# A change to a kernel

A Trainium2 kernel in raw Bass. Each change is traced through the code before it is run; then its result is given, and at the end why.

## The inputs

From the reference program:

~~~python
D_MODEL = 1024
BATCH = 1
SEQ = 256
DEPTH = 1
CHUNK = 64
Q_BLOCK = 128
RMS_EPS = 1e-6
ROPE_THETA = 10000.0
MAX_STREAM_OFFSET_CHUNKS = 512
DA_HEADS = 8
DA_HEAD_DIM = 64
DA_QK_WIDTH = DA_HEADS * 2 * DA_HEAD_DIM
DA_V_DIM = 2 * DA_HEAD_DIM
DA_V_WIDTH = DA_HEADS * DA_V_DIM
MLA_HEADS = 8
MLA_Q_RANK = 384
MLA_KV_RANK = 256
MLA_NOPE_DIM = 128
MLA_ROPE_DIM = 64
MLA_V_DIM = 128
MLA_QK_DIM = MLA_NOPE_DIM + MLA_ROPE_DIM
MLA_V_WIDTH = MLA_HEADS * MLA_V_DIM
IN_SPLITS = (DA_QK_WIDTH, DA_QK_WIDTH, DA_V_WIDTH, MLA_Q_RANK, MLA_KV_RANK, MLA_ROPE_DIM,
             D_MODEL, D_MODEL)
IN_COLS = sum(IN_SPLITS)
D_FF = ((8 * D_MODEL // 3 + 255) // 256) * 256
RET_HEADS = 8
RET_QK_DIM = 64
RET_V_DIM = 128
DSA_HEADS = 8
DSA_HEAD_DIM = 64
DSA_KV_LATENT = 128
IDX_HEADS = 8
IDX_DIM = 64
IDX_TOPK = 256
N_BUCKETS = 32
MAX_DISTANCE = 128
N_GROUPS = 4
EXPERTS_PER_GROUP = 4
N_EXPERTS = N_GROUPS * EXPERTS_PER_GROUP
EXPERT_FF = 256
EXPERT_TOPK = 2
MOE_BLOCK = 4096
def setup_inputs(seed=0):
    out = dict(first_inputs(seed))
    for name, value in second_inputs(seed + 1).items():
        if name != "x":
            out[name + "_2"] = value
    return out
def setup_inputs(seed=0):
    import zlib
    import numpy as np
    out = dict(_drawn_inputs(seed))
    spreads = {}
    factors = {'q_a_norm': 6.802,
     'kv_a_norm': 4.676,
     'b_ada_2': 8.0,
     'norm_mix_g_2': 5.597,
     'ret_gn_g_2': 8.0,
     'dsa_kv_norm_g_2': 8.0,
     'rel_bias_2': 6.849,
     'b_gate_2': 8.0,
     'norm_ffn_g_2': 5.275,
     'b_group_router_2': 8.0,
     'b_expert_router_2': 8.0}
    for name, (base, spread) in spreads.items():
        noise = np.random.default_rng([zlib.crc32(name.encode()), seed]).standard_normal(out[name].shape)
        drawn = base * np.exp(spread * noise) if base else spread * noise
        out[name] = __import__('jax').numpy.asarray(drawn.astype(out[name].dtype))
    for name, factor in factors.items():
        out[name] = (out[name] * factor).astype(out[name].dtype)
    return out
~~~

## The kernel

This version passes the check below. Parts that the changes do not touch are left out, as marked.

~~~python
from contextlib import ExitStack
import numpy as np
import concourse.bass as bass
from concourse import mybir
F32 = mybir.dt.float32
F32R = mybir.dt.float32r
I32 = mybir.dt.int32
ALU = mybir.AluOpType
ACT = mybir.ActivationFunctionType
AX = mybir.AxisListType
P = 128
D = 1024
S = 256
NT = S // P
DK = D // P
CHUNK = 64
HEADS = 8
W = 512
# ... lines 19 to 24 left out
EPS = 1e-6
# ... lines 26 to 45 left out
TWO_PI_PARTS = (6.28125, 0.0019350051879882812, 3.01991598819e-07)
ROUND = 12582912.0
SM_DA, SM_CQ, SM_CKV, SM_LT, SM_B, SM_END = 0, 128, 512, 768, 896, 916
# ... lines 49 to 55 stand in the diff
JOB_NAMES = [j[0] for j in JOBS]
DA_FILL = [(1, 1, 1)] * 5 + [(1, 2, 1), (0, 0, 1)] + [(0, 1, 1)] * 3
MLA_FILL = [1] * (HEADS + 2)
IDX_FILL = [1] * 5 + [0] * 3
RET_FILL = [1] * 9
# ... lines 61 to 69 left out
def shape_constants():
# ... lines 71 to 91 left out
    x[:, X_BEFORE:X_BEFORE + P] = np.triu(np.ones((P, P), np.float32), 1)
# ... lines 93 to 105 left out
    order = [(f"in{n}", DK, "act") for n in (0, 1, 2, 3, 6, 7, 4, 5, 8, 9, 10)]
# ... lines 107 to 118 left out
    for name, nk, engine in order:
# ... lines 120 to 130 left out
def plan_turns():
    order = [(f"x1.{g}", "dve") for g in range(4)]
# ... lines 133 to 154 left out
    order += [(f"x2.{g}", "dve") for g in range(4)]
    order += [(f"ffn{e}", "dve") for e in range(N_FFN)]
    order += [("ad4", "act"), ("ad5", "act")]
# ... lines 158 to 164 stand in the diff
            order += [(f"re.{g}", "dve") for g in range(4)]
        if 1 <= h <= HEADS:
            order.append((f"dsp{h - 1}", "act"))
# ... lines 168 to 175 left out
    for number, (name, engine) in enumerate(order):
# ... lines 177 to 230 left out
        self.engine, self.done, self.n = engine, done, 0
# ... lines 232 to 239 left out
def two_blocks(nc, ins, consts, one_hot_d, small_d, lambda_d, router_d, rel_rows, out):
    ctx = ExitStack()
    with ctx:
# ... lines 243 to 261 left out
        ones = sb("ones", [P, 1])
        gain_col = sb("gain_col", [P, DK])
        mod = sb("mod", [P, 6 * D])
        rows = sb("rows", [P, 4, D])
# ... lines 266 to 285 left out
        rows_r = rounded("rows", [P, 4, D])
        mod_r = rounded("mod", [P, 4, D])
        arena_r = rounded("arena", [P, N_ARENA])
        probs_r = rounded("probs", [P, 3, S])
        lin = psum("lin", [P, 4, W])
# ... lines 291 to 313 left out
        gate1 = mod[:, 2 * D:6 * D].rearrange("p (t n) -> p t n", t=NT)
# ... lines 315 to 317 left out
        idq_t = mod[:, 0:2 * D].rearrange("p (g n) -> p g n", g=8)
# ... lines 319 to 321 left out
        early_slots = [rows[:, r, :] for r in (0, 2, 3)]
# ... lines 323 to 336 left out
        y_slots = [lin[:, 1, :], turn[:, 1, :]]
        y_first = [mod[:, 4 * D:5 * D], rows[:, 0, :]]
# ... lines 339 to 347 left out
        def raw_tiles(u, n=1):
            return slots(u, n, raw, rows, mod[:, 0:4 * D].rearrange("p (s n) -> p s n", s=4),
# ... lines 350 to 359 left out
        def columns_bank(number, g):
            return lin[:, 2 * (number % 2) + g, 0:S] if g < 2 else sco[:, g - 2, 0:S]
        act_s, _ = carve(4096, NT, EW)
        hid, _ = carve(4608, NT, EW)
        y_bank = [[lin[:, 2, :], lin[:, 3, :]], [sco[:, 0, :], sco[:, 1, :]]]
# ... lines 365 to 373 left out
        jobs = {}
        at, n_act, n_dve = ss_at, 0, 0
        for name, width, eps, n, tokens in JOBS:
            if name.startswith("ret"):
                n_dve += 1
            else:
# ... lines 380 to 385 stand in the diff
        route_y, route_x, r_eq4 = st("route", 8, 2), st("route", 14, 8), member[:, 0:8]
        def ss(name, a):
            return stat[:, jobs[name][1] + a:jobs[name][1] + a + 1]
        def rstd(name, t):
            if name not in jobs:
                name, t = f"{name}.{t}", 0
            at = jobs[name][1] + jobs[name][4] + t
# ... lines 393 to 403 left out
        rows_in = [sem(f"rows{r}_landed") for r in range(3)]
# ... lines 405 to 409 left out
        ada_done = sem("ada_products_accumulated")
        shift_summed = sem("shift_and_scale_summed")
        shift_out = sem("shift_and_scale_copied")
        early_summed = sem("early_rows_summed")
        early_out = sem("early_rows_copied")
# ... lines 415 to 426 left out
        sq_act = sem("squares_by_act")
# ... lines 428 to 436 left out
        x_ready = sem("residual_updated")
# ... lines 438 to 464 left out
        first_rows = sem("sums_of_first_token_block")
# ... lines 466 to 485 left out
        dve_step = sem("dve_step")
# ... lines 487 to 517 left out
        def _(sp):
# ... lines 519 to 621 left out
            sp.dma_start(rows[0:DK, 0, 0:P], ins["ln_mix_pre"].rearrange("a (k p) -> (a k) p", p=P))\
# ... lines 623 to 630 left out
            def load_early(n):
# ... lines 632 to 635 left out
                if n >= 3:
                    sp.wait_ge(ada_done, n - 2)
# ... lines 638 to 646 left out
            sp.dma_start(rows[:, 1, :], row_source("ln_mix_post")).then_inc(rows_in[1], 16)
            load("wo0")
            sp.wait_ge(ada_done, 2 * DK)
            sp.dma_start(rows[:, 2, :], row_source("ln_ffn_pre")).then_inc(rows_in[2], 16)
            sp.dma_start(rows[:, 3, :], row_source("ln_ffn_post")).then_inc(rows_in[2], 16)
# ... lines 652 to 660 left out
            sp.dma_start(rows[:, 2:4, :].rearrange("p a n -> p (a n)"), gate_src).then_inc(rows_in[2], 16)
# ... lines 662 to 664 left out
            sp.dma_start(rows[:, 0, :], row_source("norm_ffn_g_2")).then_inc(rows_in[0], 16)
            sp.dma_start(rows[:, 1, :], row_source("norm_final_g_2")).then_inc(rows_in[1], 16)
# ... lines 667 to 674 left out
        def rotate(engine, step, temp, v, cos, sin, nsin, groups, out=None):
# ... lines 676 to 685 left out
        def _(pool):
            step = Counted(pool, pool_step)
            step(pool.memset(st("neg_half"), -0.5))
            pool.memset(ones[:, :], 1.0).then_inc(mod_clear, 1)
            def clear_rows(n, c):
                pool.memset(mod[:, c], 0.0).then_inc(mod_clear, 1)
                pool.wait_ge(mod_clear, n)
                pool.dma_start(mod[0:1, c], ins["b_ada_2"][:, c]).then_inc(bias_in, 16)
# ... lines 694 to 711 left out
            def norm_job(name):
                number, at, width, eps, n, n_act, n_dve, tokens = jobs[name]
# ... lines 714 to 731 left out
            pool.tensor_scalar(st("half_r"), stat[:, jobs["x1"][1] + 2:jobs["x1"][1] + 4], 0.5, None, ALU.mult)\
# ... lines 733 to 754 left out
            def ada_early(n):
# ... lines 756 to 759 left out
                if k:
                    pool.wait_ge(ada_done, n)
                acc = mod[:, half * D:(half + 1) * D]
                step(pool.tensor_scalar(early_slots[n % 3], early_slots[n % 3], c_col[:, k:k + 1], None, ALU.mult))
                pool.tensor_tensor(acc, acc, early_slots[n % 3], ALU.add).then_inc(ada_done, 1)
# ... lines 765 to 774 left out
            pool.dma_start(rows[:, 0, :], row_source("norm_mix_g_2")).then_inc(pool_rows_in[0], 16)
            pool.dma_start(rows[:, 1, :], row_source("ret_gn_g_2")).then_inc(pool_rows_in[1], 16)
            with pool.Fori(0, 4) as i:
                for k in range(DK):
                    pool.wait_ge(ada_done, i * DK + (2 * DK + k - 3))
                    pool.dma_start(ada_slots[k % 4], ada_source(k, bass.ds(i * D + 2 * D, D)))\
                        .then_inc(ada_in[k % 4], 16)
            norm_jobs("ffn.0", "u.1")
            pool.wait_ge(x_ready, 2 * NT)
# ... lines 784 to 797 left out
            for n in range(HEADS):
                norm_job(f"ret{n}")
                at = jobs[f"ret{n}"][1]
# ... lines 801 to 815 left out
        def _(act):
# ... lines 817 to 819 left out
            def split(u, shift=0, looped=False):
                if u >= U_MOE:
# ... lines 822 to 828 left out
                    act.activation(hi_tiles(u, n), raw_tiles(u, n), ACT.Copy).then_inc(hi_ready, n)
# ... lines 830 to 834 left out
                act.activation(w_hi[:, s, :], raw[:, s, :], ACT.Copy).then_inc(hi_ready, 1)
# ... lines 836 to 839 left out
            def fill(n, until=None):
                end = unit_at[0] + n if until is None else BLOCKS[until][1] + BLOCKS[until][2]
                while unit_at[0] < end:
                    split_to(unit_at[0] + LEAD + 1)
                    unit_at[0] += 1
                    for name in BLOCK_NAMES:
                        if BLOCKS[name][1] + BLOCKS[name][2] == unit_at[0]:
                            if BLOCKS[name][3] == "act":
                                evacuate(name)
                        if name in ("gt0", "gt1", "gt2") and sum(BLOCKS[name][1:3]) + 2 == unit_at[0]:
                            gate_tanh(name)
            def evacuate(name):
# ... lines 852 to 856 left out
                if name in ("jn6", "jn7"):
                    at = 4 if n == 6 else 0
                    for g in range(4):
                        i = act.activation(idq_t[:, at + g, :], columns_bank(number, g), ACT.Copy)
                    i.then_inc(evac["act"], 1)
                    return
                if name == "jn8":
                    for t in range(NT):
                        act.activation(zz[:, t, DKV:DKV + P], lin[:, bank + t, 0:P], ACT.Copy)
                        i = act.activation(zz[:, t, IN2_W - P:IN2_W], lin[:, bank + t, P:2 * P], ACT.Copy)
                    i.then_inc(evac["act"], 1)
                    return
                for t in range(NT):
                    if kind == "in" and n >= 8:
                        c = (n - 8) * W
                        i = act.activation(gate1[:, t, c:c + W], lin[:, bank + t, :], ACT.Tanh,
                                           scale=st("half_r", t, 1))
                    elif kind == "in" and n < 6:
                        i = act.activation(qkv[:, t, n * W:(n + 1) * W], lin[:, bank + t, :], ACT.Copy,
                                           scale=rstd("x1", t))
                    elif kind == "in":
                        c, w = (n - 6) * W, IN1[n][1]
                        i = act.activation(lat[:, t, c:c + w], lin[:, bank + t, 0:w], ACT.Copy, scale=rstd("x1", t))
                    elif kind == "ukv":
                        i = act.activation(kvb[t][:, n * W:(n + 1) * W], lin[:, bank + t, :], ACT.Copy)
                    elif kind == "uq":
                        i = act.activation(qb[:, t, n * W:(n + 1) * W], lin[:, bank + t, :], ACT.Copy)
                    else:
                        w = LOADS[name][2]
                        i = act.activation(zz[:, t, n * W:n * W + w], lin[:, bank + t, 0:w], ACT.Copy)
# ... lines 887 to 892 left out
            def block_loop(first, pairs, target, scale=lambda t: 1.0, start=None):
                number, u0, units, _, _ = BLOCKS[first]
                assert u0 + LEAD <= split_at[0] <= u0 + 4 and unit_at[0] == u0
                def pair(i, looped):
                    for j in range(2):
# ... lines 898 to 906 left out
                        for t in range(NT):
                            e = act.activation(target[:, t, bass.ds(i * (2 * W) + j * W, W)],
                                               lin[:, bank + t, :], ACT.Copy, scale=scale(t))
# ... lines 910 to 917 left out
            def turned_hi(name, hi, k0, nk):
                act.wait_ge(turned, TURNS[name][0] + 1)
                src = bank_of(name)[:, 0:nk * S].rearrange("p (k n) -> p k n", k=nk)
                act.activation(hi[:, k0:k0 + nk, :], src, ACT.Copy).then_inc(turn_hi, 1)
            def rows_hi(label, t, scale=1.0):
                for g in (2 * t, 2 * t + 1):
                    act.wait_ge(turned, TURNS[f"{label}.{g}"][0] + 1)
                    act.activation(a_hi[:, 4 * (g % 2):4 * (g % 2) + 4, t * P:(t + 1) * P],
                                   bank_of(f"{label}.{g}").rearrange("p (k n) -> p k n", k=4), ACT.Copy, scale=scale)\
                        .then_inc(turn_hi, 1)
            def turned_copy(name, targets):
                act.wait_ge(turned, TURNS[name][0] + 1)
                for dst, src, scale in targets:
                    i = act.activation(dst, src, ACT.Copy, scale=scale)
                i.then_inc(freed["act"], 1)
            def squares(name, sources):
                for a, src in enumerate(sources):
                    if sq_at[0]:
                        act.wait_ge(sq_act, sq_at[0])
                    sq_at[0] += 1
                    junk = act_junk[:, 0:int(np.prod(src.shape[1:]))]
                    if len(src.shape) == 3:
                        junk = junk.rearrange("p (a n) -> p a n", a=src.shape[1])
                    act.activation(junk, src, ACT.Square, accum_out=ss(name, a)).then_inc(sq_act, 1)
# ... lines 942 to 962 left out
            def gained_hi(g):
                act.wait_ge(turned, TURNS[f"x1.{g}"][0] + 1)
                for k in range(4):
                    kt = 4 * (g % 2) + k
                    i = act.activation(a_hi[:, kt, g // 2 * P:(g // 2 + 1) * P], bank_of(f"x1.{g}")[:, k * P:(k + 1) * P],
                                       ACT.Copy, scale=gain_col[:, kt:kt + 1])
                i.then_inc(turn_hi, 1)
            act.wait_ge(pool_step, 1)
            act.activation(st("route", 30, 1), st("neg_half", 0, 1), ACT.Copy)
# ... lines 972 to 978 left out
            squares("x1", [x[:, t, :] for t in range(NT)])
            gained_hi(2)
            gained_hi(3)
            def start_step(k):
                if k == 3:
                    act.wait_ge(consts_in, 96)
                    act.activation(c_col[:, :], probs[:, 0, 0, 0:DK], ACT.Silu).then_inc(silu_c, 1)
                    act.activation(router_hi[:, :, :], router[:, :, :], ACT.Copy).then_inc(route_hi, 1)
# ... lines 987 to 999 left out
            squares("cq", [lat[:, t, 0:QR] for t in range(NT)])
            squares("ckv", [lat[:, t, QR:QR + KVR] for t in range(NT)])
# ... lines 1002 to 1008 left out
            def ada_out(n0, n1):
                for n in range(n0, n1):
                    turned_copy(f"ad{n}", [(mod[:, n * W:(n + 1) * W], bank_of(f"ad{n}"), 1.0)])
            def shift_copied(n0, n1):
                for n in range(n0, n1):
                    act.wait_ge(shift_summed, n + 1)
                    act.activation(mod[:, n * W:(n + 1) * W], sco[:, n % 2, :], ACT.Copy).then_inc(shift_out, 1)
# ... lines 1016 to 1021 left out
            for i in range(HEADS + 2):
# ... lines 1023 to 1032 left out
                if i >= 2:
                    act.wait_ge(turned, TURNS[f"dao{i - 2}"][0] + 1)
                    squares(f"da{i - 2}", [bank_of(f"dao{i - 2}")[:, P * t:P * t + P] for t in range(NT)])
# ... lines 1036 to 1058 left out
            rows_hi("mg", 0, 0.5)
            split_to(u_next + 4)
            rows_hi("mg", 1, 0.5)
# ... lines 1062 to 1067 left out
            squares("wo.0", [lin[:, b, :] for b in banks])
            split_to(u_next + LEAD)
            act.wait_ge(used, u_next)
            rows_hi("x2", 0)
            squares("wo.1", [lin[:, b + 1, :] for b in banks])
            split_to(u_next + 4)
            unit_at[0] = u_next
            rows_hi("x2", 1)
            shift_copied(0, 2)
            act.wait_ge(x_ready, NT)
            squares("x2", [x[:, t, :] for t in range(NT)])
            def silu_step(scale, u_end, shift=0):
                act.wait_ge(used, u_end + shift)
                for t in range(NT):
                    act.activation(act_s[:, t, :], lin[:, t, 0:EW], ACT.Silu, scale=scale(t)).then_inc(silud, 1)
            def mlp(name, label, n, scale=lambda t: 1.0):
# ... lines 1084 to 1093 left out
                def one(e, u, last=False, shift=0, shift_e=0):
                    act.wait_ge(turned, turn0 + e + 1 + shift_e)
                    act.activation(b_hi[:, 0:2, :], turn[:, 0, :].rearrange("p (k n) -> p k n", k=2), ACT.Copy)\
# ... lines 1097 to 1111 left out
                    u += 2 if e == n - 1 else 6
                split_at[0] = min(u + LEAD - 1, N_UNITS)
                unit_at[0] = u
# ... lines 1115 to 1131 stand in the diff
            split_to(u_next + 4)
            rows_hi("u", 1)
            block_loop("jn0", 3, zz)
            fill(0, "jn8")
            act.wait_ge(evac["act"], BLOCKS["jn8"][4])
            squares("lt", [zz[:, t, DKV:DKV + P] for t in range(NT)])
# ... lines 1138 to 1147 left out
                                (probs_t[:, :, 0:64], zz[:, :, IK:IK + 64], 1.0),
                                (probs_t[:, :, 64:128], zz[:, :, IK:IK + 64], 1.0),
                                (dv[:, :, :], b[:, :, 64:128], 1.0)])
# ... lines 1151 to 1157 stand in the diff
                act.activation(tmp.rearrange("p a n -> p (a n)"), zz[:, t, RG:RG + D], ACT.Tanh, scale=0.5)\
                   .then_inc(tanh_ready, 1)
            for i in range(HEADS):
                act.wait_ge(idx_scored, i + 1)
                if i >= 2:
# ... lines 1163 to 1170 stand in the diff
                turned_copy(f"rto{n}", [(zz[:, t, RV + n * P:RV + (n + 1) * P], b[:, P * t:P * t + P],
                                         rstd(f"ret{n}", t)) for t in range(NT)])
                act.wait_ge(freed["act"], TURNS[f"rto{n}"][2])
                act.nop().then_inc(ret_scaled, 1)
            for i in range(HEADS + 2):
# ... lines 1176 to 1183 left out
                if i <= HEADS:
                    fill(RET_FILL[i])
# ... lines 1186 to 1204 left out
            rows_hi("mh", 0, 0.5)
            split_to(u_next + 4)
            rows_hi("mh", 1, 0.5)
# ... lines 1208 to 1212 left out
            act.wait_ge(x_ready, 2 * NT + 1)
            squares("v.0", [x[:, 0, :]])
            split_to(u_next + 4)
            rows_hi("v", 0)
            act.wait_ge(x_ready, 2 * NT + 2)
            squares("v.1", [x[:, 1, :]])
            split_to(u_next + 6)
            unit_at[0] = u_next
            rows_hi("v", 1)
            act.wait_ge(xn_ready, 3 * NT)
            for t in range(NT):
                act.activation(xn_hi[:, t, :], xn[:, t, :], ACT.Copy).then_inc(rows_hi_ready, 1)
            def first_silu(t):
# ... lines 1226 to 1229 left out
                act.activation(act_s[:, t, :], lin[:, t, 0:EW], ACT.Silu).then_inc(silud, 1)
            def first_turn_hi(t):
                act.wait_ge(turned, TURNS[("moe0", "moe0b")[t]][0] + 1)
                c = slice(t * P, (t + 1) * P)
                act.activation(b_hi[:, 0:2, c], turn[:, 0, :].rearrange("p (k n) -> p k n", k=2)[:, :, c], ACT.Copy)\
                   .then_inc(turn_hi, 1)
            def expert_silu(p):
                act.wait_ge(used, gate_up_unit(p) + 4)
                for t in range(NT if dense(p) else 1):
                    act.activation(act_s[:, t, :], lin[:, t, 0:EW], ACT.Silu).then_inc(silud, 1)
            def expert_hi(p):
                act.wait_ge(turned, TURNS[f"moe{p}"][0] + 1)
                n = S if dense(p) else P
                act.activation(b_hi[:, 0:2, 0:n], turn[:, 0, 0:2 * n].rearrange("p (k n) -> p k n", k=2), ACT.Copy)\
                   .then_inc(turn_hi, 1)
            def side(p, step):
                for name in SIDE.get((p, step), ()):
                    act.wait_ge(side_filled, SIDE_ORDER.index(name) + 1)
                    if name.startswith("gather"):
                        act.activation(xc_hi[:, int(name[6:]), :], turn[:, 1, 0:SP_W], ACT.Copy).then_inc(side_hi, 1)
                    elif name.startswith("spread"):
                        c = slice(int(name[6:]) * P, (int(name[6:]) + 1) * P)
                        act.activation(spread[:, :, c], turn[:, 1, 0:SP_W].rearrange("p (q n) -> p q n", q=n_small),
                                       ACT.Copy).then_inc(side_free, 1)
                    else:
                        act.activation(slot_gate[:, 0:N_EXP - DENSE], turn[:, 1, 0:N_EXP - DENSE], ACT.Copy)\
                           .then_inc(side_free, 1)
            def slot_sums_hi(p):
# ... lines 1258 to 1261 left out
                for n in range(2):
                    act.activation(y_hi[:, n * W:(n + 1) * W], y_slots[n], ACT.Copy).then_inc(slots_hi, 1)
# ... lines 1264 to 1266 left out
            act.activation(mix[0:20, 0:S], sco[0:20, 0, 0:S], ACT.Copy).then_inc(routed_out, 1)
# ... lines 1268 to 1280 left out
            for t in range(NT):
# ... lines 1282 to 1285 left out
                for n in range(2):
                    act.activation(y_first[t][:, n * W:(n + 1) * W], y_bank[t][n], ACT.Copy,
# ... lines 1288 to 1311 left out
            for t in range(NT):
                act.wait_ge(x_ready, 3 * NT + t + 1)
                squares(f"fin.{t}", [x[:, t, :]])
        @block.vector
        def _(dve):
# ... lines 1317 to 1336 left out
            def fill(n, until=None):
                end = unit_at[0] + n if until is None else BLOCKS[until][1] + BLOCKS[until][2]
                while unit_at[0] < end:
                    split_to(unit_at[0] + LEAD + 1)
                    unit_at[0] += 1
                    for name in BLOCK_NAMES:
                        if BLOCKS[name][1] + BLOCKS[name][2] == unit_at[0] and BLOCKS[name][3] == "dve":
                            evacuate(name)
            def evacuate(name):
# ... lines 1346 to 1352 left out
                if kind == "gt":
                    dve.wait_ge(rows_in[2], 48)
                    bias = rows[:, 2 + n // 2, (n % 2) * W:(n % 2) * W + W]
                    for t in range(NT):
                        i = dve.tensor_tensor(gate2[:, t, c], lin[:, bank + t, :], bias, ALU.add)
                    i.then_inc(done, 1)
                elif kind in ("pa", "ro"):
# ... lines 1360 to 1362 left out
                    for t in range(NT):
                        i = dve.scalar_tensor_tensor(out=gate[:, t, c], in0=gate[:, t, c], scalar=1.0,
                                                     in1=lin[:, bank + t, :], op0=ALU.add, op1=ALU.mult)
# ... lines 1366 to 1376 left out
            def merge_rows(name, gate, t):
                n = int(name[2:])
                c, cb = slice(n * W, (n + 1) * W), slice(D + n * W, D + (n + 1) * W)
                step(dve.scalar_tensor_tensor(out=gate[:, t, cb], in0=gate[:, t, cb], scalar=1.0,
                                              in1=lin[:, 2 * (BLOCKS[name][0] % 2) + t, :], op0=ALU.add, op1=ALU.mult))
# ... lines 1382 to 1395 left out
            def gated_rows(n, t, done):
# ... lines 1397 to 1399 left out
                step(dve.tensor_tensor(tmp[:, 0, :], lin[:, bank + t, :], mod[:, 2 * D + n * W:2 * D + (n + 1) * W],
# ... lines 1401 to 1406 left out
            def ada_part(g0, i, k):
                n_s = len(ada_slots)
                dve.wait_ge(ada_in[k % n_s], i * (16 * DK // n_s) + 16 * (k // n_s + 1))
                if k:
                    dve.wait_ge(ada_done, i * DK + (g0 * DK + k))
                acc = mod[:, bass.ds(i * D + g0 * D, D)]
                dve.scalar_tensor_tensor(out=acc, in0=ada_slots[k % n_s], scalar=c_col[:, k:k + 1], in1=acc,
                                         op0=ALU.mult, op1=ALU.add).then_inc(ada_done, 1)
# ... lines 1415 to 1450 left out
            def wait_norm(name):
                dve.wait_ge(rstd_ready, jobs[name][0] + 1)
# ... lines 1453 to 1493 left out
            def weighted(t, banks, gain, name=None):
                for n in range(2):
                    if name is not None:
                        dve.wait_ge(sq_act, jobs[f"{name}.{t}"][5] + min(0, n + 1 - jobs[f"{name}.{t}"][4]))
                    step.mark(dve.tensor_tensor(xn[:, t, n * W:(n + 1) * W], banks[n], gain[:, n * W:(n + 1) * W],
                                                ALU.mult))
            def add_normed(name, t):
                wait_norm(f"{name}.{t}")
                step.wait()
                dve.scalar_tensor_tensor(out=x[:, t, :], in0=xn[:, t, :], scalar=rstd(name, t), in1=x[:, t, :],
                                         op0=ALU.mult, op1=ALU.add).then_inc(x_ready, 1)
# ... lines 1505 to 1652 left out
            def wo_weighted(t):
                weighted(t, [lin[:, b + t, :] for b in banks], rows[:, 1, :], "wo")
            def wo_rows(t):
                add_normed("wo", t)
                dve.wait_ge(x_ready, t + 1)
                gained(t, rows[:, 2, :]).then_inc(xn_ready, 1)
# ... lines 1659 to 1673 left out
            def hidden(e, gate):
                dve.wait_ge(silud, 2 * e)
                for t in range(NT):
                    i = dve.scalar_tensor_tensor(out=hid[:, t, :], in0=act_s[:, t, :], scalar=gate(t),
                                                 in1=lin[:, t, EW:2 * EW], op0=ALU.mult, op1=ALU.mult)
# ... lines 1679 to 1720 left out
            def gain_u():
                dve.wait_ge(shift_out, 4)
                dve.wait_ge(pool_rows_in[0], 16)
                step(dve.scalar_tensor_tensor(out=mod[:, D:2 * D], in0=mod[:, D:2 * D], scalar=1.0, in1=rows[:, 0, :],
                                              op0=ALU.add, op1=ALU.mult))
            mlp("FFN", N_FFN, 0, lambda i, k: ada_part(2, i, k), gain_u)
            dve.wait_ge(first_rows, 3)
            u_next = BLOCKS["jn0"][1]
            weighted(0, y_bank[0], rows[:, 3, :], "ffn")
            add_normed("ffn", 0)
            dve.wait_ge(x_ready, NT + 1)
            step(gained(0, mod[:, D:2 * D]))
            dve.wait_ge(used, u_next)
            weighted(1, y_bank[1], rows[:, 3, :], "ffn")
            modulated("u", 0, mod[:, 0:D])
            add_normed("ffn", 1)
            rows_lo("u", 0)
            dve.wait_ge(x_ready, 2 * NT)
            step(gained(1, mod[:, D:2 * D]))
            split_to(u_next + LEAD)
            modulated("u", 1, mod[:, 0:D])
# ... lines 1742 to 1753 left out
            def gate_rows(t):
                dve.wait_ge(tanh_ready, t + 1)
                dve.wait_ge(pool_rows_in[1], 16)
                g = zz[:, t, RG:RG + D]
                step(dve.scalar_tensor_tensor(out=g, in0=tmp.rearrange("p a n -> p (a n)"), scalar=1.0, in1=g,
                                              op0=ALU.add, op1=ALU.mult))
                dve.nop().then_inc(gated_half, 1)
                step(dve.scalar_tensor_tensor(out=g, in0=g, scalar=0.5, in1=rows[:, 1, :], op0=ALU.mult,
                                              op1=ALU.mult))
                if t == 1:
                    dve.nop().then_inc(rows_used, 1)
            for i in range(HEADS):
# ... lines 1766 to 1772 left out
                        step.mark(dve.scalar_tensor_tensor(out=mix[:, c], in0=probs[:, i % 2, 0, c], scalar=w,
                                                           in1=mix[:, c], op0=ALU.mult, op1=ALU.add))
# ... lines 1775 to 1782 stand in the diff
            step.wait()
            def top_round(t, r):
# ... lines 1785 to 1805 left out
            for i in range(HEADS + 3):
# ... lines 1807 to 1815 left out
                if i <= HEADS:
                    fill(RET_FILL[i])
                if i >= 3:
                    ret_out(i - 3)
                if 1 <= i <= HEADS:
# ... lines 1821 to 1828 left out
                    at = jobs[f"ret{n}"][1]
# ... lines 1830 to 1865 left out
            step(dve.scalar_tensor_tensor(out=mod[:, 4 * D:5 * D], in0=mod[:, 4 * D:5 * D], scalar=1.0,
                                          in1=rows[:, 0, :], op0=ALU.add, op1=ALU.mult))
# ... lines 1868 to 1875 left out
            def gain_v(t):
                dve.wait_ge(x_ready, 2 * NT + t + 1)
                step(gained(t, mod[:, 4 * D:5 * D]))
            dve.wait_ge(first_rows, 5)
            gated_rows(1, 0, x_ready)
            gain_v(0)
            split_to(u_next + 1)
            modulated("v", 0, mod[:, 3 * D:4 * D])
            split_to(u_next + 2)
            dve.wait_ge(used, u_next)
            gated_rows(1, 1, x_ready)
# ... lines 1887 to 1889 left out
            modulated("v", 1, mod[:, 3 * D:4 * D])
# ... lines 1891 to 1896 left out
            def first_hidden(t):
                silus[0] += 1
                dve.wait_ge(silud, silus[0])
                dve.tensor_tensor(hid[:, t, :], act_s[:, t, :], lin[:, t, EW:2 * EW], ALU.mult).then_inc(hid_ready, 1)
# ... lines 1901 to 1993 left out
            def expert_hidden(p):
# ... lines 1995 to 1997 left out
                for t in range(tokens):
# ... lines 1999 to 2002 left out
                    i = dve.scalar_tensor_tensor(out=hid[:, t, :], in0=act_s[:, t, :], scalar=gate,
                                                 in1=lin[:, t, EW:2 * EW], op0=ALU.mult, op1=ALU.mult)
# ... lines 2005 to 2054 left out
            for p in range(1, N_EXP):
# ... lines 2056 to 2070 left out
                if p == LAST_DENSE:
                    dve.wait_ge(y_first_out, 2 * NT)
                    dve.wait_ge(freed["act"], TURNS["ad11"][2])
                    for t in range(NT):
                        step(dve.tensor_tensor(y_first[t], y_first[t], mod[:, 5 * D:6 * D], ALU.mult))
                        step(dve.tensor_tensor(x[:, t, :], x[:, t, :], y_first[t], ALU.add))
            dve.wait_ge(freed["act"], TURNS["ad11"][2])
            for t in range(NT):
                dve.wait_ge(y_done, t + 1)
                weighted(t, y_bank[t], mod[:, 5 * D:6 * D])
                step.wait()
                dve.tensor_tensor(x[:, t, :], x[:, t, :], xn[:, t, :], ALU.add).then_inc(x_ready, 1)
            dve.wait_ge(x_ready, 4 * NT)
            dve.wait_ge(rows_in[1], 32)
            for t in range(NT):
                wait_norm(f"fin.{t}")
                dve.scalar_tensor_tensor(out=xn[:, t, :], in0=x[:, t, :], scalar=rstd("fin", t), in1=rows[:, 1, :],
                                         op0=ALU.mult, op1=ALU.mult).then_inc(xn_ready, 1)
        @block.tensor
        def _(pe):
# ... lines 2091 to 2168 left out
            def unit_rest(name, part, t):
# ... lines 2170 to 2172 left out
                for k in range(UK):
                    kt = part * UK + k
                    pe.matmul(lin[:, bank + t, :], hi[:, kt, c], wl[:, k, :], start=False, stop=False)
                    i = pe.matmul(lin[:, bank + t, :], lo[:, kt, c], wh[:, k, :], start=False, stop=kt == nk_all - 1)
# ... lines 2177 to 2221 left out
            def fill(n, until=None):
                end = unit_at[0] + n if until is None else BLOCKS[until][1] + BLOCKS[until][2]
                while unit_at[0] < end:
                    for name in BLOCK_NAMES:
                        _, u0, units, _, _ = BLOCKS[name]
                        if u0 <= unit_at[0] < u0 + units:
                            if unit_at[0] == u0:
                                bank_free(name)
                            product_unit(name, unit_at[0] - u0)
                    unit_at[0] += 1
# ... lines 2232 to 2294 left out
            def shift_sums(n0, n1):
                pe.wait_ge(ada_done, 2 * DK)
                for n in range(n0, n1):
                    if n >= 2:
                        pe.wait_ge(shift_out, n - 1)
                    pe.matmul(sco[:, n % 2, :], ones[:, :].broadcast_to([P, P]), mod[:, n * W:(n + 1) * W],
                              start=True, stop=True).then_inc(shift_summed, 1)
            def ada_sums(n0, n1):
                pe.wait_ge(ada_done, DK * ((n1 + 1) // 2))
                for n in range(n0, n1):
                    pe.matmul(turn_bank(f"ad{n}"), ones[:, :].broadcast_to([P, P]), mod[:, n * W:(n + 1) * W],
                              start=True, stop=True).then_inc(turned, 1)
# ... lines 2307 to 2310 left out
            pe.transpose(sco[:, 0, 0:DK], rows[0:DK, 0, 0:P], ident[0:DK, 0:DK]).then_inc(gain_turned, 1)
# ... lines 2312 to 2402 left out
            def mlp(name, label, n, rows_label, count):
                u = BLOCKS[name][1]
                turn0, _, freed0 = TURNS[f"{label}0"]
                def gate_up(u, shift=0):
                    for half in range(2):
                        pe.wait_ge(lo_ready, u + 2 * half + 2 + shift)
                        s = (u + 2 * half) % NSLOT
                        for k in range(4):
                            kt = 4 * half + k
                            rh, rl = (v[:, s:s + 2, k * EW:(k + 1) * EW] for v in (w_hi, w_lo))
                            for t in range(NT):
                                c = slice(t * P, (t + 1) * P)
                                i = three(lin[:, t, :].rearrange("p (a n) -> p a n", a=2), a_hi[:, kt, c],
                                          a_lo[:, kt, c], rh, rl, kt == 0, kt == DK - 1)
                        i.then_inc(used, 2)
                def first_gate_up(u):
                    for t in range(NT):
                        dst = lin[:, t, :].rearrange("p (a n) -> p a n", a=2)
# ... lines 2421 to 2441 left out
                def last_down(e, u):
                    pe.wait_ge(turn_hi, HI_MADE[f"{label}{e}"])
                    pe.wait_ge(hi_ready, u + 2)
                    for k in range(2):
                        s = (u + k) % NSLOT
                        for n_ in range(2):
                            pe.matmul(y_bank[0][n_], b_hi[:, k, 0:P], w_hi[:, s, n_ * W:(n_ + 1) * W], start=False,
# ... lines 2449 to 2451 left out
                    for t in range(NT):
                        c = slice(t * P, (t + 1) * P)
                        for k in range(2):
                            s = (u + k) % NSLOT
                            for n_ in range(2):
                                wh, wl = (v[:, s, n_ * W:(n_ + 1) * W] for v in (w_hi, w_lo))
                                if t == 0:
                                    pe.matmul(y_bank[t][n_], b_hi[:, k, c], wl, start=False, stop=False)
                                    i = pe.matmul(y_bank[t][n_], b_lo[:, k, c], wh, start=False, stop=k == 1)
                                else:
                                    i = three(y_bank[t][n_], b_hi[:, k, c], b_lo[:, k, c], wh, wl, False, k == 1)
# ... lines 2463 to 2473 left out
                def down(e, u, first=False, shift=0, shift_e=0):
                    pe.wait_ge(freed["dve"], freed0 + e + shift_e)
                    for k in range(2):
                        pe.wait_ge(lo_ready, u + k + 1 + shift)
                        s = (u + k) % NSLOT
                        for n_ in range(2):
                            wc = slice(n_ * W, (n_ + 1) * W)
                            for t in range(NT):
                                c = slice(t * P, (t + 1) * P)
                                i = three(y_bank[t][n_], b_hi[:, k, c], b_lo[:, k, c], w_hi[:, s, wc], w_lo[:, s, wc],
# ... lines 2484 to 2520 left out
            mlp("FFN", "ffn", N_FFN, "x2", 1)
            ada_sums(4, 6)
# ... lines 2523 to 2529 stand in the diff
                turn_all(f"rt{g}", [col(zz[:, t, c:c + W], g) for c in (RQ, RK) for t in range(NT)])
            fill(1)
# ... lines 2532 to 2543 left out
            m.then_inc(turned, 1)
            turn_r(3)
# ... lines 2546 to 2552 stand in the diff
                if i >= 2:
                    pe.wait_ge(relud, i - 1)
                r = slice(64 * (i % 2), 64 * (i % 2) + 64)
# ... lines 2556 to 2561 stand in the diff
                        pe.wait_ge(relud, HEADS)
                    else:
                        pe.wait_ge(decayed, i - 1)
                    r = slice(64 * (i % 2), 64 * (i % 2) + 64)
                    q, k = rt_t[r, i // 2, 0:S], rt_t[r, i // 2, S:2 * S]
# ... lines 2567 to 2574 stand in the diff
                          P)
            for i in range(HEADS + 2):
                fill(DSA_FILL[i])
# ... lines 2578 to 2611 left out
            def count_groups():
                pe.wait_ge(extra_in, 16)
                pe.wait_ge(grouped, 1)
                every, before = ones[:, :].broadcast_to([P, P]), extra[:, X_BEFORE:X_BEFORE + P]
# ... lines 2616 to 2621 left out
            def gate_up_products(t, hi, lo, u, half, k):
                kt = 4 * half + k
                rh, rl = (v[:, :, k * EW:(k + 1) * EW] for v in (hi_tiles(u + 2 * half, 2), lo_tiles(u + 2 * half, 2)))
                return three(lin[:, t, :].rearrange("p (a n) -> p a n", a=2), hi, lo, rh, rl, kt == 0, kt == DK - 1)
            def gate_up_high(t, u, half):
                pe.wait_ge(hi_ready, u + 2 * half + 2)
                for k in range(4):
                    kt = 4 * half + k
                    rh = hi_tiles(u + 2 * half, 2)[:, :, k * EW:(k + 1) * EW]
                    pe.matmul(lin[:, t, :].rearrange("p (a n) -> p a n", a=2), a_hi[:, kt, t * P:(t + 1) * P], rh,
                              start=kt == 0, stop=False)
            def gate_up_rest(t, u, half, k):
                kt = 4 * half + k
                c = slice(t * P, (t + 1) * P)
                dst = lin[:, t, :].rearrange("p (a n) -> p a n", a=2)
# ... lines 2637 to 2676 left out
            def first_down():
# ... lines 2678 to 2680 left out
                for t in range(NT):
                    pe.wait_ge(freed["dve"], TURNS[("moe0", "moe0b")[t]][2])
                    c = slice(t * P, (t + 1) * P)
                    for k in range(2):
                        wh, wl = hi_tiles(u + k)[:, 0, :], lo_tiles(u + k)[:, 0, :]
                        for n in range(2):
                            wc = slice(n * W, (n + 1) * W)
                            i = three(y_bank[t][n], b_hi[:, k, c], b_lo[:, k, c], wh[:, wc], wl[:, wc], k == 0, k == 1)
# ... lines 2689 to 2771 left out
            def expert_down(p):
# ... lines 2773 to 2777 left out
                for k in range(2):
                    pe.wait_ge(lo_ready, u + k + 1)
                    wh, wl = hi_tiles(u + k)[:, 0, :], lo_tiles(u + k)[:, 0, :]
                    for n in range(2):
                        wc = slice(n * W, (n + 1) * W)
                        if q is None:
                            for t in range(NT):
                                c = slice(t * P, (t + 1) * P)
                                i = three(y_bank[t][n], b_hi[:, k, c], b_lo[:, k, c], wh[:, wc], wl[:, wc],
# ... lines 2787 to 2794 left out
            def last_down(p):
# ... lines 2796 to 2798 left out
                for k in range(2):
                    for n in range(2):
                        pe.matmul(y_bank[0][n], b_hi[:, k, 0:P], hi_tiles(u + k)[:, 0, n * W:(n + 1) * W], start=False,
# ... lines 2802 to 2804 left out
                for t in range(NT):
                    c = slice(t * P, (t + 1) * P)
                    for k in range(2):
                        for n in range(2):
                            wh, wl = (v(u + k)[:, 0, n * W:(n + 1) * W] for v in (hi_tiles, lo_tiles))
                            if t == 0:
                                pe.matmul(y_bank[t][n], b_hi[:, k, c], wl, start=False, stop=False)
                                i = pe.matmul(y_bank[t][n], b_lo[:, k, c], wh, start=False, stop=k == 1)
                            else:
                                i = three(y_bank[t][n], b_hi[:, k, c], b_lo[:, k, c], wh, wl, False, k == 1)
                    i.then_inc(y_done, 1)
            def spread_sums(q):
                for n in range(2):
                    pe.wait_ge(slots_lo, 2 * q + n + 1)
                    for t in range(NT):
                        to = spread[:, q, t * P:(t + 1) * P]
                        pe.matmul(y_bank[t][n], to, y_hi[:, n * W:(n + 1) * W], start=False, stop=False)
                        pe.matmul(y_bank[t][n], to, y_lo[:, n * W:(n + 1) * W], start=False, stop=False)
# ... lines 2823 to 2876 left out
~~~

## The check

Each version is built for the chip and then run in the instruction-level simulator with its race detector on. The run must end, and the outputs must be finite and agree with the reference within bounds. A version can fail by a data race, a semaphore race, a deadlock, NaN or inf, wrong values, a read of memory that it has not written, or a refusal by the build. The simulator fills memory that was never written with NaN and refuses most reads of bytes that still belong to an earlier tile.

## Change 1, to the kernel above

~~~diff
--- before.py
+++ after.py
@@ -49,7 +49,7 @@
 JOBS = [("x1", D, EPS, 2, 2), ("cq", QR, EPS, 2, 2), ("ckv", KVR, EPS, 2, 2)]
 JOBS += [(f"da{n}", 2 * DA_HD, EPS, 2, 2) for n in range(HEADS)]
 JOBS += [("wo.0", D, EPS, 2, 1), ("wo.1", D, EPS, 2, 1), ("x2", D, EPS, 2, 2)]
-JOBS += [("ffn.0", D, EPS, 1, 1), ("ffn.1", D, EPS, 1, 1), ("u.0", D, EPS, 1, 1), ("u.1", D, EPS, 1, 1)]
+JOBS += [("ffn.0", D, EPS, 2, 1), ("u.0", D, EPS, 1, 1), ("ffn.1", D, EPS, 1, 1), ("u.1", D, EPS, 1, 1)]
 JOBS += [("lt", P, EPS, 2, 2)]
 JOBS += [(f"ret{n}", 1, GN_EPS, 4, 2) for n in range(HEADS)]
 JOBS += [("v.0", D, EPS, 1, 1), ("v.1", D, EPS, 1, 1), ("fin.0", D, EPS, 1, 1), ("fin.1", D, EPS, 1, 1)]
@@ -158,7 +158,7 @@
     order += [(f"u.{g}", "dve") for g in range(4)]
     order += [("rt0", "act"), ("rt1", "act"), ("lt", "act"), ("rt2", "act"), ("lat", "act"), ("rt3", "act")]
     order += [("dt4", "act")]
-    order += [(f"ad{n}", "act") for n in range(8, 12)]
+    order += [(f"ad{n}", "act") for n in range(9, 12)]
     order += [(f"rto{h}", "act") for h in range(HEADS)]
     for h in range(HEADS + 2):
         if h == 0:
@@ -380,6 +380,9 @@
                 n_act += n
             jobs[name] = (len(jobs), at, width, eps, n, n_act, n_dve, tokens)
             at += n + tokens
+        n_u, n_ffn = jobs["u.0"][5], jobs["ffn.1"][5]
+        jobs["ffn.1"] = jobs["ffn.1"][:5] + (n_u,) + jobs["ffn.1"][6:]
+        jobs["u.0"] = jobs["u.0"][:5] + (n_ffn,) + jobs["u.0"][6:]
         assert at <= N_STAT, at
         logit = arena[:, 5120:5160].rearrange("p (t n) -> p t n", t=NT)
         r_em, r_oh = arena[:, 5160:5192], arena[:, 5192:5224]
@@ -1115,17 +1118,18 @@
             act.wait_ge(rstd_ready, jobs["x2"][0] + 1)
             mlp("FFN", "ffn", N_FFN, lambda t: rstd("x2", t))
             act.wait_ge(first_rows, 3)
-            squares("ffn.0", [lin[:, 2:4, :]])
+            squares("ffn.0", [lin[:, 2, :], lin[:, 3, :]])
             u_next = BLOCKS["jn0"][1]
             act.wait_ge(used, u_next)
             squares("ffn.1", [sco[:, 0:2, :]])
             act.wait_ge(x_ready, NT + 1)
             squares("u.0", [x[:, 0, :]])
             ada_out(4, 6)
+            act.wait_ge(early_summed, 3)
+            act.activation(mod[:, 8 * W:9 * W], lin[:, 2, :], ACT.Copy).then_inc(early_out, 1)
+            rows_hi("u", 0)
             split_to(u_next + LEAD)
-            rows_hi("u", 0)
             for n in range(2):
-                act.wait_ge(early_summed, n + 1)
                 act.activation(mod[:, (6 + n) * W:(7 + n) * W], lin[:, n, :], ACT.Copy).then_inc(early_out, 1)
             act.wait_ge(x_ready, NT + 2)
             squares("u.1", [x[:, 1, :]])
@@ -1151,7 +1155,7 @@
             turned_copy("rt3", [(rt_t[:, 3, :], bank_of("rt3"), 1.0)])
             fill(0, "jn7")
             turned_copy("dt4", [(idk_t[:, :], bank_of("dt4"), 1.0)])
-            ada_out(8, 12)
+            ada_out(9, 12)
             def gate_rows(t):
                 if t:
                     act.wait_ge(gated_half, t)
@@ -1163,8 +1167,8 @@
                     act.wait_ge(idx_acc, i - 1)
                 act.activation(probs[:, i % 2, 0, :], sco[:, i % 2, 0:SC_W], ACT.Relu).then_inc(relud, 1)
                 fill(IDX_FILL[i])
-                if i in (2, 5):
-                    gate_rows((i - 2) // 3)
+                if i in (0, 3):
+                    gate_rows(i // 3)
             def ret_scale(n):
                 act.wait_ge(rstd_ready, jobs[f"ret{n}"][0] + 1)
                 b = bank_of(f"rto{n}")
@@ -1775,8 +1779,8 @@
                 step.wait()
                 dve.nop().then_inc(idx_acc, 1)
                 fill(IDX_FILL[i])
-                if i in (3, 6):
-                    gate_rows((i - 3) // 3)
+                if i in (1, 4):
+                    gate_rows(i // 3)
             step(dve.tensor_scalar(mix[:, :], mix[:, :], (64 ** -0.5) * (HEADS ** -0.5), None, ALU.mult))
             for c in (CHUNK, P + P + CHUNK):
                 step.mark(dve.memset(mix[0:CHUNK, c:c + CHUNK], NEG))
@@ -2523,7 +2527,12 @@
             for n in range(2):
                 pe.matmul(lin[:, n, :], ones[:, :].broadcast_to([P, P]), mod[:, (6 + n) * W:(7 + n) * W],
                           start=True, stop=True).then_inc(early_summed, 1)
+            pe.wait_ge(x_ready, NT + 1)
+            pe.wait_ge(ada_done, 5 * DK)
+            pe.matmul(lin[:, 2, :], ones[:, :].broadcast_to([P, P]), mod[:, 8 * W:9 * W], start=True, stop=True)\
+              .then_inc(early_summed, 1)
             turn_first("u", NT + 1)
+            pe.wait_ge(early_out, 1)
             block_loop("jn0", 3, "u", NT + 1)
             fill(0, "jn8")
             def turn_r(g):
@@ -2546,7 +2555,7 @@
             fill(0, "jn7")
             pe.wait_ge(freed["act"], TURNS["lat"][2])
             turn_all("dt4", [probs_t[:, t, 0:P] for t in range(NT)] + [zz[:, t, DKV:DKV + P] for t in range(NT)])
-            ada_sums(8, 12)
+            ada_sums(9, 12)
             pe.wait_ge(evac["act"], BLOCKS["jn7"][4])
             pe.wait_ge(freed["act"], TURNS["dt4"][2])
             for i in range(HEADS):
@@ -2556,6 +2565,8 @@
                 scores(sco[:, i % 2, :], idq_t[r, i // 2, :], idk_t[r, 0:S]).then_inc(idx_scored, 1)
                 fill(IDX_FILL[i])
             for i in range(HEADS + 1):
+                if i == 0:
+                    fill(RET_FILL[0])
                 if i < HEADS:
                     pe.wait_ge(freed["act"], TURNS[f"rt{i // 2}"][2])
                     if i < 2:
@@ -2567,8 +2578,8 @@
                     b = sco[:, i % 2, :]
                     pe.matmul(b[:, 0:S], k[:, 0:P], q[:, 0:S], start=True, stop=True)
                     pe.matmul(b[:, S:SC_W], k[:, P:S], q[:, P:S], start=True, stop=True).then_inc(ret_scored, 1)
-                fill(RET_FILL[i])
                 if i >= 1:
+                    fill(RET_FILL[i])
                     h = i - 1
                     pe.wait_ge(decayed, i)
                     weigh(f"rto{h}", probs_t[:, h % 2, :], [zz[:, t, RV + h * P:RV + (h + 1) * P] for t in range(NT)],
~~~

### Trace

1. Hunks in order.
- JOBS: "ffn.0" goes from n=1 to n=2, and "u.0" moves ahead of "ffn.1". This touches `stat` columns, `sq_act` and `rstd_ready` numbers.
- `plan_turns`: "ad8" leaves the turn order.
- `jobs`: field 5 is exchanged between "u.0" and "ffn.1".
- ACT FFN tail: two squares for "ffn.0", an ad8 copy from `lin[:, 2, :]`, `rows_hi("u", 0)` before `split_to`, and the per-n `early_summed` wait removed.
- ACT `ada_out(9, 12)`, and ACT `gate_rows` at i = 0, 3.
- DVE `gate_rows` at i = 1, 4.
- PE: an ad8 sum into `lin[:, 2, :]`, a wait on `early_out`, and `ada_sums(9, 12)`.
- PE retention loop: the first fill moves before the first scores.

2. Squares count. Let B be the ACT squares before "ffn.0". The JOBS loop gives ffn.0 = B+2, u.0 = B+3, ffn.1 = B+4, u.1 = B+5. The ACT code issues `squares("ffn.0", [lin[:, 2, :], lin[:, 3, :]])` (B+1, B+2), `squares("ffn.1", ...)` (B+3), u.0 (B+4), u.1 (B+5). The tuple is `(len(jobs), at, width, eps, n, n_act, ...)`, so index 5 is `n_act`. The exchange gives ffn.1 = B+3 and u.0 = B+4, which matches issue order. "lt" then starts from B+5 on both sides.

3. Can the new norm order stall? The body of `norm_jobs` is left out; taken in JOBS order it does ffn.0, u.0, ffn.1, u.1. DVE runs `add_normed("ffn", 0)`, waits `x_ready` NT+1, then `weighted(1, ...)`, `modulated("u", 0, ...)`, `add_normed("ffn", 1)`. u.0 needs only `x_ready` NT+1 and ACT's B+4, and ACT reaches that after `used` u_next. DVE wants u.0 before ffn.1, so the Pool order suits it. There is no cycle.

4. Width of "ffn.0": `ss(name, a)` uses columns at+0 and at+1, with the rstd at +2. The shape n=2, tokens=1 is that of "wo.0", so `norm_job` has such a case already. `at` grows by one column, and `assert at <= N_STAT` depends on a constant that is left out. This stays a small unseen risk.

5. Is `lin[:, 2, :]` free when PE writes the ad8 sum? `y_bank[0]` is `lin` 2 and 3. Its readers are the two ffn.0 squares on ACT and `weighted(0, ...)` on DVE. PE does `pe.wait_ge(x_ready, NT + 1)`, and that increment is on `add_normed("ffn", 0)`. It waits `rstd_ready` for ffn.0, which follows Pool's use of both squares, and `step.wait()` covers `weighted`. Both readers are finished, and the bank collision that the Trainium skill warns of in its PSUM page is excluded here.

6. Is the input complete? `mod[:, 8 * W:9 * W]` is the first half of `mod[:, 4D:5D]`, part index 4. `ada_part(2, i, k)` brings `ada_done` to 16 + 8(i+1): i=0 gives 24, i=2 gives 40, i=3 gives 48. Part 4 is i=2, and `5 * DK` = 40 is its final value. DVE issues these parts in `mlp("FFN", ...)`, before x_ready NT+1, so PE cannot wait for ever. The fp32 operands have the same form as in `ada_sums`: a broadcast ones stationary and W = 512 columns, one bank.

7. ad8 copy: ACT waits `early_summed` 3, then overwrites `mod[:, 8W:9W]` from `lin[:, 2, :]`. Increments 1 and 2 are the sums into `lin` 0 and 1 and 3 is the new one, all on PE in order. Matmuls complete in program order by the Trainium skill's TensorE page, so 3 also covers the two later copies whose own waits went. The overwrite follows PE's read of the same bytes.

8. `early_out` now has three increments: ad8, ad6, ad7. The added `pe.wait_ge(early_out, 1)` protects `lin[:, 2, :]` before `block_loop("jn0", ...)`. Question: are `lin` 0 and 1 still protected? The numbering of jn0 is left out. If jn0 starts in banks 2 and 3, as the new wait suggests, jn1 reaches banks 0 and 1 only after jn0's t=1 products. Those need `rows_hi("u", 1)`, which ACT issues after both early copies and whose increment, ACT being strict FIFO, follows them. An unseen wait of `early_out` at 2 elsewhere would now be met one copy sooner; none is printed.

9. Does moving `rows_hi("u", 0)` before `split_to` deadlock? It waits `turned` for u.0 and u.1, which PE makes in `turn_first` from xn. DVE produces that xn (`modulated("u", 0, ...)`) before its own `split_to(u_next + LEAD)`, so no split past u_next feeds it on the printed lines. PE's new `early_out` wait comes after `turn_first`, and ACT's ad8 copy precedes `rows_hi`. The chains run PE sum, ACT copy, ACT rows and PE sum, PE turns, ACT rows. The write of `a_hi` follows `act.wait_ge(used, u_next)`, so FFN readers are done.

10. Removing "ad8": `ada_sums(9, 12)` waits `DK * 6` = 48, as with 8 to 12, and `ada_out(9, 12)` matches. Later bank parity may shift, but `turn_bank` and `bank_of` work by name. Hard-coded `turn[:, 0, :]` already serves every consecutive ffn turn, so those do not follow parity. moe0's products need the v rows' hi and lo, so the earlier turns are drained. The body of the plan and any reference to `TURNS["ad8"]` are left out. The ad8 copy precedes ad9's on ACT, so a consumer waiting for ad9 also has it.

11. gate_rows on ACT, i=0: `tmp` is written by Tanh from `zz[:, t, RG:RG + D]`. The RG columns come from the blocks evacuated by ACT before `fill(0, "jn7")`, and waits such as `evac["act"]` for jn8 intervene. Earlier DVE use of `tmp` cannot be fully read. Rotation or latent work before the rt and lat turns is finished, since ACT has copied those turns before this loop.

12. Counts: ACT i=0 gives `tanh_ready` 1. DVE i=1 consumes it after `idx_acc` 2 and gives `gated_half` 1. ACT i=3 waits `idx_acc` 2, then `gated_half` 1, and DVE i=1 needs no later ACT trip. ACT gives tanh 2 at i=3 and DVE consumes it at i=4. The write of `tmp` at i=3 is ordered by `gated_half` after the first DVE read. Trips 6 and 7 have no gate. `rows_used` comes earlier, after the read of `rows[:, 1, :]`; a second increment of it in this window is not printed.

13. DVE index: at i=1, `i // 3` = 0, and at i=4 it is 1. ACT: 0 gives 0 and 3 gives 1. They agree.

14. PE retention: the old order was scores 0, fill 0, then scores i, fill i, weigh. Now fill 0 precedes scores 0, and trips 1 to 8 keep their order. All nine fills remain. Fill 0 takes a unit whose tiles were split ahead, since each fill splits to unit + LEAD + 1 and one unit of lead suffices. `bank_free` concerns blocks completed in earlier trips, evacuated in the matching ACT and DVE fills. Neither needs scores 0.

15. Weighing: no printed line gives a certain fault. The riskiest new access is the PE write of `lin[:, 2, :]`, closed by `pe.wait_ge(x_ready, NT + 1)` on entry and `pe.wait_ge(early_out, 1)` on exit. Remaining risks are unseen: the `N_STAT` margin, a stale `early_out` count and earlier readers of `tmp`. The forecast is that the version passes.

Verdict before the run: it passes the check (chance of passing: 75 in 100).

### Result

The version passed the check. It also gave the right result on a Trainium2 chip.

## Why change 1 passed

A near version failed with a data race:

~~~text
PsumBankConflict: PSUM bank conflict (core 0): Activation READ(lin) and the earlier DVE READ(lin) both use PSUM bank 2, partitions 0-31, and nothing orders them: the earlier instruction is DVE instruction #461 and engine Activation is only synchronized with DVE instructions through #459.
Prior Instruction I-3860 : DVE TensorTensor wait:S[sums_of_first_token_block]>=3 out=[dt.float32@arena_set:[[14736, 128], [1, 512]]] in=[dt.float32@lin_set+1024:[[2048, 128], [1, 512]], dt.float32@rows_set+3072:[[4096, 128], [1, 512]]] op=AluOpType.mult  update:S[dve_step]++1
[cut]
~~~

From that version to this one:

~~~diff
--- before.py
+++ after.py
@@ -50,5 +50,5 @@
 JOBS += [(f"da{n}", 2 * DA_HD, EPS, 2, 2) for n in range(HEADS)]
 JOBS += [("wo.0", D, EPS, 2, 1), ("wo.1", D, EPS, 2, 1), ("x2", D, EPS, 2, 2)]
-JOBS += [("ffn.0", D, EPS, 1, 1), ("u.0", D, EPS, 1, 1), ("ffn.1", D, EPS, 1, 1), ("u.1", D, EPS, 1, 1)]
+JOBS += [("ffn.0", D, EPS, 2, 1), ("u.0", D, EPS, 1, 1), ("ffn.1", D, EPS, 1, 1), ("u.1", D, EPS, 1, 1)]
 JOBS += [("lt", P, EPS, 2, 2)]
 JOBS += [(f"ret{n}", 1, GN_EPS, 4, 2) for n in range(HEADS)]
@@ -381,4 +381,7 @@
             jobs[name] = (len(jobs), at, width, eps, n, n_act, n_dve, tokens)
             at += n + tokens
+        n_u, n_ffn = jobs["u.0"][5], jobs["ffn.1"][5]
+        jobs["ffn.1"] = jobs["ffn.1"][:5] + (n_u,) + jobs["ffn.1"][6:]
+        jobs["u.0"] = jobs["u.0"][:5] + (n_ffn,) + jobs["u.0"][6:]
         assert at <= N_STAT, at
         logit = arena[:, 5120:5160].rearrange("p (t n) -> p t n", t=NT)
@@ -1116,10 +1119,10 @@
             mlp("FFN", "ffn", N_FFN, lambda t: rstd("x2", t))
             act.wait_ge(first_rows, 3)
-            squares("ffn.0", [lin[:, 2:4, :]])
+            squares("ffn.0", [lin[:, 2, :], lin[:, 3, :]])
             u_next = BLOCKS["jn0"][1]
+            act.wait_ge(used, u_next)
+            squares("ffn.1", [sco[:, 0:2, :]])
             act.wait_ge(x_ready, NT + 1)
             squares("u.0", [x[:, 0, :]])
-            act.wait_ge(used, u_next)
-            squares("ffn.1", [sco[:, 0:2, :]])
             ada_out(4, 6)
             act.wait_ge(early_summed, 3)
@@ -1728,10 +1731,10 @@
             dve.wait_ge(first_rows, 3)
             u_next = BLOCKS["jn0"][1]
-            weighted(0, y_bank[0], rows[:, 3, :])
+            weighted(0, y_bank[0], rows[:, 3, :], "ffn")
             add_normed("ffn", 0)
             dve.wait_ge(x_ready, NT + 1)
             step(gained(0, mod[:, D:2 * D]))
             dve.wait_ge(used, u_next)
-            weighted(1, y_bank[1], rows[:, 3, :])
+            weighted(1, y_bank[1], rows[:, 3, :], "ffn")
             modulated("u", 0, mod[:, 0:D])
             add_normed("ffn", 1)
~~~

The easiest break is bank 2 of `lin`. After `first_rows` reaches 3, ACT squares it for "ffn.0" and DVE multiplies it in `weighted(0, ...)`. The PSUM page of the Trainium skill says ScalarE and VectorE reads of one bank and quadrant collide, so two reads need an order.

The order comes from `dve.wait_ge(sq_act, jobs[f"{name}.{t}"][5] + min(0, n + 1 - jobs[f"{name}.{t}"][4]))`, enabled by the argument "ffn". With B squares before, "ffn.0" has n = 2 and count B+2. DVE waits for B+1 before bank 2 and B+2 before bank 3, matching the two separate squares. For "ffn.1", n = 1; the exchanged field gives B+3 for both halves, matching its square being issued before that of "u.0".

The near version called `weighted` without the name, skipping that wait. Its message shows the DVE multiply holding only `S[sums_of_first_token_block]>=3`, reading `lin_set+1024`, bank 2. The ACT partner is cut; it is likely `squares("ffn.0", [lin[:, 2:4, :]])`, behind the same wait. The kernel before this change already passed the name; this change splits the square and keeps the counts matched.

The rule comes from the message and the skill page; the ordering comes from the code.

The trace in hindsight. Steps 2, 5 and 15 carried the forecast. Step 2's recount, "ffn.1 = B+3 and u.0 = B+4", holds. Step 5 ordered the new PE write after both readers, but no step tested the ACT read against the DVE read of bank 2, and none applied the `sq_act` wait in `weighted`, which the near version's calls left switched off.



Steps 3, 8, 10, 11, 12 and 14 lean on left-out lines: `norm_job`, jn0's bank number, the turn plan, earlier uses of `tmp`, the body of `Counted`, and `bank_free`. The pass settles the `N_STAT` assertion, and for this simulated run the `early_out` and `tmp` doubts.

To carry over. When a reduction over PSUM banks is split or reordered, recompute the count that the other engine waits for before reading each bank. A wait enabled by an optional argument must be confirmed at every call, because a read against a read on one bank also conflicts.
